# A change to a kernel

A Trainium2 kernel in raw Bass. Each change is traced through the code before it is run; then its result is given, and at the end why.

## The inputs

From the reference program:

~~~python
D_MODEL = 1024
BATCH = 1
SEQ = 512
DEPTH = 1
DEC_BATCH = 8
DEC_SEQ = 1
PAST_LEN = 4096
PAGE_SIZE = 128
RET_HEADS = 4
RET_QK_DIM = D_MODEL // 16
RET_V_DIM = D_MODEL // 8
RET_WIDTH = RET_HEADS * RET_V_DIM
CHUNK = 128
ROPE_BASE = 10000.0
POOL_WINDOWS = (2, 4, 8, 16)
POOL_GROUPS = len(POOL_WINDOWS)
POOL_WIDTH = D_MODEL - RET_WIDTH
POOL_GROUP_DIM = POOL_WIDTH // POOL_GROUPS
POOL_BUF = max(POOL_WINDOWS) - 1
Q_W = RET_HEADS * RET_QK_DIM
K_W = RET_HEADS * RET_QK_DIM
V_W = RET_WIDTH
G_W = RET_WIDTH
IN_WIDTH = Q_W + K_W + V_W + G_W + POOL_WIDTH
SPLITS = [Q_W, Q_W + K_W, Q_W + K_W + V_W, Q_W + K_W + V_W + G_W]
MIX_WIDTH = RET_WIDTH + POOL_WIDTH
N_EXPERTS = 64
TOP_K = 8
N_EXPERT_GROUPS = 8
TOP_GROUPS = 4
EXPERT_DIM = D_MODEL // 4
SHARED_DIM = EXPERT_DIM
ROUTE_SCALE = 2.5
MOE_BLOCK = 1024
EPS = 1e-6
kernel_name = 'hybrid_retention_pool_moe_step'
_drawn_inputs = setup_inputs
def setup_inputs(seed: int = 0) -> dict:
    key = jax.random.key(seed)
    ks = jax.random.split(key, 28)
    f32 = jnp.float32
    def nrm(k, shape, scale):
        return jax.random.normal(k, shape, f32) * scale
    return {
        'x_prompt': nrm(ks[0], (BATCH, SEQ, D_MODEL), 1.0),
        'x_sample': nrm(ks[1], (DEC_BATCH, DEC_SEQ, D_MODEL), 1.0),
        'c_prompt': nrm(ks[2], (BATCH, D_MODEL), 1.0),
        'c_sample': nrm(ks[3], (DEC_BATCH, D_MODEL), 1.0),
        'state_ret': nrm(ks[4], (DEPTH, DEC_BATCH, RET_HEADS, RET_QK_DIM, RET_V_DIM), 1.0),
        'state_pool': nrm(ks[5], (DEPTH, DEC_BATCH, POOL_BUF, POOL_WIDTH), 1.0),
        'norm1': 1.0 + nrm(ks[6], (DEPTH, D_MODEL), 0.02),
        'norm2': 1.0 + nrm(ks[7], (DEPTH, D_MODEL), 0.02),
        'norm_f': 1.0 + nrm(ks[8], (D_MODEL,), 0.02),
        'w_ada': nrm(ks[9], (DEPTH, D_MODEL, 6 * D_MODEL), 0.02),
        'b_ada': nrm(ks[10], (DEPTH, 6 * D_MODEL), 0.02),
        'w_in': nrm(ks[11], (DEPTH, D_MODEL, IN_WIDTH), D_MODEL ** -0.5),
        'w_out': nrm(ks[12], (DEPTH, MIX_WIDTH, D_MODEL), MIX_WIDTH ** -0.5),
        'w_pool': nrm(ks[13], (DEPTH, POOL_GROUPS, POOL_GROUP_DIM, POOL_GROUP_DIM), POOL_GROUP_DIM ** -0.5),
        'pool_scale': 1.0 + nrm(ks[14], (DEPTH, POOL_WIDTH), 0.1),
        'w_router': nrm(ks[15], (DEPTH, D_MODEL, N_EXPERTS), D_MODEL ** -0.5),
        'router_bias': nrm(ks[16], (DEPTH, N_EXPERTS), 0.01),
        'w_exp_gate': nrm(ks[17], (DEPTH, N_EXPERTS, D_MODEL, EXPERT_DIM), D_MODEL ** -0.5),
        'w_exp_up': nrm(ks[18], (DEPTH, N_EXPERTS, D_MODEL, EXPERT_DIM), D_MODEL ** -0.5),
        'w_exp_down': nrm(ks[19], (DEPTH, N_EXPERTS, EXPERT_DIM, D_MODEL), EXPERT_DIM ** -0.5),
        'w_sh_gate': nrm(ks[20], (DEPTH, D_MODEL, SHARED_DIM), D_MODEL ** -0.5),
        'w_sh_up': nrm(ks[21], (DEPTH, D_MODEL, SHARED_DIM), D_MODEL ** -0.5),
        'w_sh_down': nrm(ks[22], (DEPTH, SHARED_DIM, D_MODEL), SHARED_DIM ** -0.5),
    }
def setup_inputs(seed=0):
    import zlib
    import numpy as np
    out = dict(_drawn_inputs(seed))
    spreads = {}
    factors = {}
    for name, (base, spread) in spreads.items():
        noise = np.random.default_rng([zlib.crc32(name.encode()), seed]).standard_normal(out[name].shape)
        drawn = base * np.exp(spread * noise) if base else spread * noise
        out[name] = __import__('jax').numpy.asarray(drawn.astype(out[name].dtype))
    for name, factor in factors.items():
        out[name] = (out[name] * factor).astype(out[name].dtype)
    return out
~~~

## The kernel

This version passes the check below. Parts that the changes do not touch are left out, as marked.

~~~python
from contextlib import ExitStack
import numpy as np
import concourse.bass as bass
from concourse import mybir
F32 = mybir.dt.float32
BF16 = mybir.dt.bfloat16
I32 = mybir.dt.int32
ALU = mybir.AluOpType
ACT = mybir.ActivationFunctionType
AX_X = mybir.AxisListType.X
ds = bass.ds
P = 128
D = 1024
KD = D // P
SEQ = 512
NS = 8
NTOK = SEQ + NS
NT = 5
# ... lines 19 to 25 left out
PAD = 16
NE = 64
EF = 256
EPS = 1e-6
NCH = 12
# ... lines 31 to 169 left out
    put("before", np.tile((np.arange(8)[None, :] < np.arange(8)[:, None]).reshape(1, 64), (P, 1)))
# ... lines 171 to 185 left out
    def __init__(self, eng, sem, start=0):
        self.eng, self.sem, self.start, self.n = eng, sem, start, 0
# ... lines 188 to 195 left out
def build(nc, I, O):
    ctx = ExitStack()
    with ctx:
        def sem(name):
            return ctx.enter_context(nc.semaphore(name))
        arena = ctx.enter_context(nc.sbuf_tensor("arena", [P, ARENA], F32))
# ... lines 202 to 222 left out
        mod = view(mod_at, (6 * D,))
        bcA_at, bcB_at, bcG_at = place(D), place(D), place(D)
        bcA, bcB, bcG = (view(a, (D,)) for a in (bcA_at, bcB_at, bcG_at))
# ... lines 226 to 229 left out
        M = place(4 * NTOK + 4 * (PAD + NTOK) + 4 * NTOK + 8 * NTOK)
# ... lines 231 to 233 left out
        def const(name, n=None, rows=P):
            n = C_SIZES[name] if n is None else n
            at = CST + C_AT[name]
            if name in LATE:
                at = LATE_AT + C_AT[name] - C_W
            return arena[0:rows, at:at + n]
# ... lines 240 to 250 left out
        gT = view(M, (4, NTOK))
        uT = view(M + 4 * NTOK, (4, PAD + NTOK))
        pT = view(M + 4 * NTOK + 4 * (PAD + NTOK), (4, NTOK))
        catT = view(M + 8 * NTOK + 4 * (PAD + NTOK), (8, NTOK))
        xg = view(M, (2, D))
# ... lines 256 to 312 left out
        scores = view(small_route, (NT, NE))
# ... lines 314 to 357 left out
        tablef = view(bcA_at, (2, NITEM), rows=1)
        g2_sample = bcB[0:NS, :]
# ... lines 360 to 365 stand in the diff
        s_ada, s_bada = [sem(f"ada_in{i}") for i in range(4)], sem("ada_bias_in")
        s_wgu, s_wqkv, s_wout = sem("w_gu_in"), sem("w_qkv_in"), sem("w_out_in")
# ... lines 368 to 370 left out
        s_adam, s_modv = sem("ada_products"), sem("mod_rows")
        s_ssq, s_var, s_std = sem("x_squares"), sem("x_var"), sem("x_std")
        s_bcm, s_bcs = sem("broadcast_products"), sem("broadcast_in_sbuf")
        s_hb, s_hTm, s_hTs = sem("h_rows"), sem("hT_done"), sem("hT_in_sbuf")
        s_gum, s_gsig, s_gv, s_uv = sem("gu_products"), sem("g_sigmoid"), sem("g_silu"), sem("u_in_sbuf")
        s_qkvm, s_vs, s_rot, s_kd = sem("qkv_products"), sem("v_in_sbuf"), sem("qk_rotated"), sem("k_decayed")
# ... lines 377 to 387 stand in the diff
        s_h2, s_h2T, s_h2Ts = sem("h2_rows_made"), sem("h2T_done"), sem("h2T_in_sbuf")
        s_rm, s_scr, s_msk, s_posm = sem("router_products"), sem("scores"), sem("chosen"), sem("slot_sums")
# ... lines 390 to 401 left out
        s_x3, s_fs, s_fv, s_fsd, s_out = (sem(n) for n in ("x3", "x3_squares", "x3_var", "x3_std", "out_rows"))
# ... lines 403 to 409 stand in the diff
            n = int(np.prod(dims))
            v = bank[i][0:rows, 0:n]
            if len(dims) == 2:
                v = v.rearrange("p (a b) -> p a b", b=dims[1])
            elif len(dims) == 3:
                v = v.rearrange("p (a b c) -> p a b c", b=dims[1], c=dims[2])
            return v
        def wait_y_free(eng, n, before):
            if before is not None:
# ... lines 419 to 426 stand in the diff
            return mod[0:rows, n * D:(n + 1) * D]
# ... lines 428 to 430 left out
        def _(sp):
# ... lines 432 to 440 left out
            sp.dma_start(mod[0:9, :], I["b_ada"][0].partition_broadcast(9)).then_inc(s_bada, 16)
            sp.dma_start(nrm[:, 0, :], I["norm1"][0].partition_broadcast(9)).then_inc(s_nrm, 16)
            sp.dma_start(nrm[:, 1, :], I["norm2"][0].partition_broadcast(9)).then_inc(s_nrm, 16)
# ... lines 444 to 465 left out
            sp.wait_ge(s_modv, 6)
# ... lines 467 to 473 left out
            sp.wait_ge(s_gum, 16)
# ... lines 475 to 484 stand in the diff
            sp.wait_ge(s_stv, 16)
# ... lines 486 to 491 left out
            sp.wait_ge(s_pc, 8)
            sp.dma_start(w_rt, I["w_router"][0].rearrange("(p k) e -> p k e", k=KD)).then_inc(s_rt, 16)
            for a in range(2):
                dst = O["ret_s"][0].rearrange("s (a b) d v -> a b d s v", b=2)
                for b in range(2):
                    sp.dma_start(dst[a, b], S0[64 * b:64 * b + 64, :, a, :]).then_inc(s_store, 16)
# ... lines 498 to 502 left out
            sp.wait_ge(s_cat, NT)
# ... lines 504 to 512 left out
            def load_gate_up(e, q):
                for i in range(2):
                    sp.dma_start(gu_w[q][:, i].unsqueeze(1), eg[i][:, ds(e, 1)]).then_inc(s_guw[q], 16)
            def load_down(e, q):
                sp.dma_start(dn_w[q].unsqueeze(1), ed[:, ds(e, 1)]).then_inc(s_dnw[q], 16)
# ... lines 518 to 523 left out
            sp.wait_ge(s_wo, NT)
            for n in range(2):
# ... lines 526 to 535 stand in the diff
            early = [expert(LOADS[n][0]) for n in (3, 4)]
            store_shared(2)
# ... lines 538 to 554 left out
            sp.dma_start(bcA, I["norm_f"].partition_broadcast(P)).then_inc(s_nf, 16)
# ... lines 556 to 574 left out
            for i, t in enumerate(END_ORDER):
                sp.wait_ge(s_out, i + 1)
                dst = O["y_p"][0, t * P:(t + 1) * P, :] if t < 4 else O["y_s"].rearrange("b s d -> (b s) d")
                sp.dma_start(dst, yin[0:ROWS[t], t, :]).then_inc(s_ost, 16)
# ... lines 579 to 582 left out
        def _(pool):
# ... lines 584 to 587 left out
            ins.then_inc(s_pad, 1)
# ... lines 589 to 591 left out
            pool.wait_ge(s_pad, 1)
# ... lines 593 to 595 left out
            for g, w in enumerate(POOL_W):
# ... lines 597 to 604 left out
                last.then_inc(s_pool, 1)
                pool.wait_ge(s_pool, g + 1)
# ... lines 607 to 615 stand in the diff
            pool.dma_start(sums[NTOK + 512:2 * NTOK, :], xg[0:NS, 0, :]).then_inc(s_zst, 16)
            pool.wait_ge(s_sca, 16)
# ... lines 618 to 620 left out
            def gather(w, par):
# ... lines 622 to 627 left out
                pool.indirect_dma_start(out=xg[:, par, :], out_offset=None, in_=h2_dram,
# ... lines 629 to 665 left out
        def _(pe):
            mm = pe.matmul
# ... lines 668 to 674 left out
            def ada_rows(c):
                pe.wait_ge(s_ada[c % 4], 16 * (c // 4 + 1))
                if c >= 2:
                    pe.wait_ge(s_modv, c if c >= 10 else c - 1)
                for h in range(2):
                    for j in range(4):
                        k = 2 * j + h
                        ins = mm(bank[ADA_BANK[c]][32 * j:32 * j + 9, :], csT[:, k, :], ada[c][:, k, :],
                                 start=(h == 0), stop=(h == 1), tile_position=(0, 32 * j))
                ins.then_inc(s_adam, 1)
            def sample_product(b, left, right, n, k, last):
                for j in range(4):
                    ins = mm(bank[b][32 * j:32 * j + NS, 0:n], left, right[:, k, j * n:(j + 1) * n],
                             start=(k == 0), stop=(k == last), tile_position=(0, 32 * j))
# ... lines 689 to 697 stand in the diff
            pe.wait_ge(s_modv, 2)
            broadcast(1, 0)
            ada_rows(3)
            pe.wait_ge(s_modv, 4)
            broadcast(0, 1)
            def transposes(src, rows, banks, done):
                sv = src.rearrange("p (q k) -> p k q", k=KD)
                for k in range(KD):
                    b = bv(banks[k // 4], 4, rows)
# ... lines 707 to 713 left out
            pe.wait_ge(s_bcs, 4)
# ... lines 715 to 729 left out
            def qkv(t, part):
                if part == 0:
                    if t == 0:
                        pe.wait_ge(s_wqkv, 16)
                        pe.wait_ge(s_uv, 8)
                        pe.wait_ge(s_bcs, 4)
                    if t >= 2:
                        pe.wait_ge(s_rot, t - 1)
                        pe.wait_ge(s_vs, t - 1)
                b = 2 * (t % 2)
                R = ROWS[t]
                for k in (2 * part, 2 * part + 1):
                    if t == 4:
                        ins = sample_product(b, hT[:, k, tcols(4)], w_qkv, 256, k, KD - 1)
                    for f in range(2 if t < 4 else 0):
                        ins = mm(bank[b + f][0:R, :], hT[:, k, tcols(t)], w_qkv[:, k, f * 512:(f + 1) * 512],
                                 start=(k == 0), stop=(k == KD - 1))
                if part == 3:
                    ins.then_inc(s_qkvm, 1)
            def qk_transposes(t):
# ... lines 750 to 756 stand in the diff
                for j in range(4):
                    ins = pe.transpose(b[:, j, :], qk_sb[0:R, t % 2, j * P:(j + 1) * P], ident[0:R, 0:R])
                ins.then_inc(s_qkT, 1)
            def retention_scores(t):
                pe.wait_ge(s_kTs, t + 1)
                pe.wait_ge(s_qTz, t + 1)
                pe.wait_ge(s_ul, 1)
                for h in range(H):
                    ins = mm(bank[5][:, h * P:(h + 1) * P], kT[:, h // 2, :], qTz[:, h, :], start=True, stop=True)
                ins.then_inc(s_scm, 1)
            def retention_out(t):
                pe.wait_ge(s_sc, t + 1)
                pe.wait_ge(s_vs, t + 1)
                pe.wait_ge(s_qTd, t + 1)
                if t >= 1:
                    pe.wait_ge(s_stv, 4 * t)
                    pe.wait_ge(s_on, t)
                for h in range(H):
                    o = bank[6][:, h * P:(h + 1) * P]
                    mm(o, scT[:, h, :], v_sb[:, t % 2, h * P:(h + 1) * P], start=True, stop=(t == 0))
                    if t >= 1:
                        ins = mm(o, qTd[:, h, :], St[:, h // 2, :], start=False, stop=True)
                pe.wait_ge(s_kd, t + 1)
                pe.wait_ge(s_p8s, 1)
                for a in range(2):
                    ins = mm(bank[7][:, a * 256:(a + 1) * 256], kd[:, a * P:(a + 1) * P],
                             v_sb[:, t % 2, a * 256:(a + 1) * 256], start=True, stop=True)
                ins.then_inc(s_o, 1)
            def o_transposes(t):
                R = ROWS[t]
                pe.wait_ge(s_on, t + 1)
                if t == 4:
# ... lines 789 to 795 stand in the diff
            qkv(0, 0)
            for g in range(4):
# ... lines 798 to 802 left out
            for part in range(1, 4):
                qkv(0, part)
            pe.wait_ge(s_p8, 1)
            pe.wait_ge(s_modv, 10)
            b = bv(7, 4, NS)
# ... lines 808 to 810 left out
            def outer(i):
                a, s4 = i // 2, i % 2
                if i == 0:
                    pe.wait_ge(s_k8, 1)
                    pe.wait_ge(s_rot, 5)
                    pe.wait_ge(s_vs, 5)
# ... lines 817 to 819 left out
                for j in range(4):
                    for b in range(2):
                        h = 2 * a + b
                        ins = mm(bank[4 + i % 2][64 * b:64 * b + 64, j * P:(j + 1) * P],
                                 kd8[:, 4 * s4 + j, h * 64:(h + 1) * 64], v_sb[0:NS, 0, h * P:(h + 1) * P],
                                 start=True, stop=True, tile_position=(0, 64 * b))
                ins.then_inc(s_outer, 1)
# ... lines 827 to 833 stand in the diff
                                 start=(s == 0), stop=(s == NS - 1), tile_position=(0, 32 * h))
                ins.then_inc(s_o, 1)
            def pool_product(i):
                g, f = i // 2, i % 2
                if i == 0:
                    pe.wait_ge(s_p8s, 1)
# ... lines 840 to 877 stand in the diff
                R = ROWS[t]
                if t >= 2:
                    pe.wait_ge(s_x2, 2 * (t - 1))
                for k in range(KD):
                    if t == 4:
                        ins = sample_product(b, catT[:, k, tcols(4)], w_out, 256, k, KD - 1)
                    for f in range(2 if t < 4 else 0):
                        ins = mm(bank[b + f][0:R, :], catT[:, k, tcols(t)], w_out[:, k, f * 512:(f + 1) * 512],
                                 start=(k == 0), stop=(k == KD - 1))
                ins.then_inc(s_wo, 1)
            def h2_tile(t):
                R = ROWS[t]
                pe.wait_ge(s_h2, t + 1)
                if t >= 1:
# ... lines 892 to 900 stand in the diff
                    pe.wait_ge(s_rt, 16)
                    pe.wait_ge(s_on, 5)
                for k in range(KD):
                    ins = mm(bank[6 if t < 3 else 7][0:ROWS[t], t * NE:(t + 1) * NE], hT[:, k, tcols(t)], w_rt[:, k, :],
                             start=(k == 0), stop=(k == KD - 1))
# ... lines 906 to 912 stand in the diff
            out_tile(1)
# ... lines 914 to 919 left out
            o_transposes(4)
            pe.wait_ge(s_cat, NT)
# ... lines 922 to 926 left out
            def gate_up(xT, cols, gb, part):
                out = bv(gb, 2, EF)
                for k in range(4 * part, 4 * part + 4):
                    for c, m, q in cols:
                        ins = mm(out[c:c + m], xT[:, k, c:c + m], gu_w[q][:, :, k, :],
# ... lines 932 to 960 left out
            def shared_gu(n, part):
                if part == 0:
                    pe.wait_ge(s_h2Ts, n + 1)
                    if n == 0:
                        pe.wait_ge(s_shw, 48)
                        pe.wait_ge(s_x2, 8)
                    if n >= 2:
                        pe.wait_ge(s_a, n - 1)
                if n < 4:
                    gate_up(hT[:, :, tcols(n)], [(0, P, 2)], n % 2, part)
                    return
                for k in range(4 * part, 4 * part + 4):
                    for j in range(4):
                        ins = mm(bank[0][32 * j:32 * j + NS, 0:P], hT[:, k, tcols(4)],
# ... lines 975 to 982 left out
            h2_tile(4)
# ... lines 984 to 991 stand in the diff
            down(0, [(0, P, 2)], 0)
# ... lines 993 to 995 left out
            for t in range(NT):
                for j in range(t + 1):
                    ins = mm(bank[7][:, t * NE:(t + 1) * NE], ones16 if j < t else tri16, msk[:, j, :],
                             start=(j == 0), stop=(j == t))
            for t in range(NT):
                mm(bank[7][0:NE, 320:321], msk[:, t, :], ones16[:, 0:1], start=(t == 0), stop=(t == NT - 1))
            for t in range(NT):
                ins = mm(bank[7][0:NE, 321:385], ones16[:, 0:NE], msk[:, t, :], start=(t == 0), stop=(t == NT - 1))
            ins.then_inc(s_posm, 1)
            shared_gu(2, 0)
# ... lines 1006 to 1012 stand in the diff
                pe.wait_ge(s_ovx, 1)
                pe.wait_ge(s_erank, 1)
                mm(bank[4][0:NE, 385:386], const("tri", NE, rows=NE), cnt[:, 1:2], start=True, stop=True).then_inc(s_ovm, 1)
            def listed_rows():
                pe.wait_ge(s_ovw, 1)
                at, NO = 8 + NE, NITEM - 4
                mm(bank[4][0:1, at:at + NO], const("ecol", rows=NE), ov_w[:, 0, :], start=True, stop=True)
                mm(bank[4][0:1, at + NO:at + 2 * NO], const("ones", 1, rows=NE), ov_w[:, 1, :], start=True, stop=True)
                mm(bank[4][0:1, at + 2 * NO:at + 2 * NO + 1], cnt[:, 1:2], const("ones", 1, rows=NE),
                   start=True, stop=True).then_inc(s_tm, 1)
            def select(w, par, tiles):
# ... lines 1024 to 1026 left out
                for c, m, g in tiles:
                    for t in range(NT):
                        ins = mm(bank[7][c:c + m, 0:6], sel[par][:, t, c:c + m], info[par][g][:, t, :],
# ... lines 1030 to 1099 left out
        def _(act):
            A = nc.scalar.activation
            ch = Chain(act, s_ap)
            act.wait_ge(s_c, 32)
            A(c_sg, c_sb, ACT.Sigmoid).then_inc(s_sig_c, 1)
            act.wait_ge(s_csT, 1)
            A(csT.rearrange("p k c -> p (k c)"), bank[0][:, 0:72], ACT.Copy).then_inc(s_csTs, 1)
# ... lines 1107 to 1113 stand in the diff
                act.wait_ge(s_x[t], 16)
                A(hT.rearrange("p k n -> p (k n)")[0:ROWS[t], 0:D], x_sb[0:ROWS[t], t, :], ACT.Square,
# ... lines 1116 to 1118 left out
            A(rstd[:, 0:NT], rstd[:, 0:NT], ACT.Sqrt).then_inc(s_std, 1)
            broadcast_copies(1, bcB)
            def hT_copies(R, t, done, dm, banks=(4, 5)):
                act.wait_ge(dm, t + 1)
                for i in range(2):
                    ins = A(hT[:, 4 * i:4 * i + 4, tcols(t)], bv(banks[i], 4, R), ACT.Copy)
# ... lines 1125 to 1127 left out
            for i in range(16):
# ... lines 1129 to 1131 left out
                if n < 4:
                    A(gT[:, n, f * HALF:(f + 1) * HALF], b, ACT.Sigmoid).then_inc(s_gsig, 1)
                else:
                    A(uT[:, n - 4, PAD + f * HALF:PAD + (f + 1) * HALF], b, ACT.Copy).then_inc(s_uv, 1)
            def v_copy(t):
                R = ROWS[t]
                act.wait_ge(s_qkvm, t + 1)
                if t >= 2:
                    act.wait_ge(s_o, t - 1)
                if t == 4:
                    ch.do(A(v_sb[0:NS, 0, 0:256], bank[0][64:64 + NS, 0:256], ACT.Copy))
                    A(v_sb[0:NS, 0, 256:512], bank[0][96:96 + NS, 0:256], ACT.Copy).then_inc(s_vs, 1)
                    return
                A(v_sb[0:R, t % 2, :], bank[2 * (t % 2) + 1][0:R, :], ACT.Copy).then_inc(s_vs, 1)
            def qkT_copies(t):
# ... lines 1147 to 1153 left out
                ch.do(A(qz[0:64, :, 0, 0:R], b[0:64, 0:2, :], ACT.Copy))
                A(qz[64:128, :, 1, 0:R], b[64:128, 0:2, :], ACT.Copy).then_inc(s_qTz, 1)
                A(kT[:, :, 0:R], b[:, 2:4, :], ACT.Copy).then_inc(s_kTs, 1)
            act.wait_ge(s_u8m, 1)
            A(u8, bank[4][0:NS, :], ACT.Copy).then_inc(s_u8, 1)
            act.wait_ge(s_ulm, 1)
            A(hb[0:BUF, 1, 0:512], bank[5][0:BUF, :], ACT.Copy).then_inc(s_ul, 1)
            act.wait_ge(s_zero_q, 1)
            v_copy(0)
            act.wait_ge(s_p8m, 1)
            A(pT[:, :, SEQ:NTOK], bv(7, 4, NS), ACT.Copy).then_inc(s_p8s, 1)
            def pool_copy(i):
                g, f = i // 2, i % 2
                if i == 0:
                    act.wait_ge(s_wpool, 32)
                    act.wait_ge(s_pool, 4)
                act.wait_ge(s_pm, i + 1)
                A(catT[:, 4 + g, f * HALF:(f + 1) * HALF], bank[POOL_BANKS[i]][:, 0:HALF], ACT.Copy,
# ... lines 1172 to 1193 stand in the diff
            A(ones16, const("ones"), ACT.Copy)
            A(tri16, const("tri"), ACT.Copy).then_inc(s_ones, 1)
            for t in range(NT):
                R = ROWS[t]
                act.wait_ge(s_x2, 2 * t + 2)
                A(squares[0:R, :], x_sb[0:R, t, :], ACT.Square, accum_out=ss[0:R, t:t + 1]).then_inc(s_ssq2, 1)
                act.wait_ge(s_var2, t + 1)
                A(rstd[0:R, t:t + 1], rstd[0:R, t:t + 1], ACT.Sqrt).then_inc(s_std2, 1)
                if t == 1:
                    act.wait_ge(s_lv, 5)
# ... lines 1204 to 1210 stand in the diff
            def gate_sigmoid(n, R, par):
                act.wait_ge(s_gm, n + 1)
                if not (isinstance(n, int) and n < 2):
                    act.wait_ge(s_a, n - 1)
                if R == NS:
                    ch.do(A(act_sg[0:NS, par, 0:P], bank[par][0:NS, 0:P], ACT.Sigmoid))
                    A(act_sg[0:NS, par, P:EF], bank[par][32:32 + NS, 0:P], ACT.Sigmoid).then_inc(s_sg, 1)
                    return
                A(act_sg[0:R, par, :], bank[par][0:R, 0:EF], ACT.Sigmoid).then_inc(s_sg, 1)
            def aT_copy(n, R, par):
# ... lines 1221 to 1223 left out
                A(aT[:, par, :, 0:R], bank[6][:, 0:256].rearrange("p (k r) -> p k r", k=2)[:, :, 0:R],
                  ACT.Copy).then_inc(s_aTs, 1)
            def y_copy(n, R, par, before=None):
                act.wait_ge(s_dm, n + 1)
                wait_y_free(act, n, before)
                if R == NS:
                    ch.do(A(Y[0:NS, par, 0:256], bank[2][0:NS, 0:256], ACT.Copy))
                    A(Y[0:NS, par, 256:512], bank[2][32:32 + NS, 0:256], ACT.Copy).then_inc(s_ya, 1)
                    return
                A(Y[0:R, par, 0:512], bank[2][0:R, :], ACT.Copy).then_inc(s_ya, 1)
            def xT_copy(w, par):
# ... lines 1235 to 1237 left out
                for i in range(2):
                    ins = A(xgT[par][:, 4 * i:4 * i + 4, :], bv(4 + i, 4, P), ACT.Copy)
                    if i == 1:
                        ins.then_inc(s_xTs, 1)
            gate_sigmoid(0, P, 0)
# ... lines 1243 to 1249 stand in the diff
            aT_copy(1, P, 1)
            y_copy(1, P, 1)
# ... lines 1252 to 1269 left out
            for w in range(1, N_ST):
                item(w, w % 2)
                for r, q, before in LOADS:
                    if before is not None and before == w - 1:
                        e = act.value_load(erank[0:1, r:r + 1], min_val=0, max_val=NE - 1)
                        act.wait_ge(s_dm, NT + w)
                        act.dma_start(dn_w[q].unsqueeze(1), ed[:, ds(e, 1)]).then_inc(s_dnw[q], 16)
# ... lines 1277 to 1283 left out
            for i, t in enumerate(END_ORDER):
                R = ROWS[t]
                act.wait_ge(s_x3, i + 1)
                A(squares_end[0:R, :], x_sb[0:R, t, :], ACT.Square, accum_out=ss[0:R, t:t + 1]).then_inc(s_fs, 1)
                act.wait_ge(s_fv, i + 1)
                A(rstd[0:R, t:t + 1], rstd[0:R, t:t + 1], ACT.Sqrt).then_inc(s_fsd, 1)
        @blk.vector
        def _(dve):
# ... lines 1292 to 1294 left out
            V.memset(ss, 1.0).then_inc(s_init, 1)
# ... lines 1296 to 1299 left out
            def add_ada(c):
# ... lines 1301 to 1310 left out
                ins.then_inc(s_modv, 1)
            def variance(cols, squares_done, n, var_done, std_done, m):
                dve.wait_ge(squares_done, n)
                TS(rstd[:, cols], ss[:, cols], 1.0 / D, EPS, ALU.mult, ALU.add).then_inc(var_done, 1)
# ... lines 1315 to 1319 left out
            def h_rows(t, scale, shift, done, shift_broadcast=None):
# ... lines 1321 to 1323 left out
                if shift_broadcast is not None:
                    dve.wait_ge(s_bcs, shift_broadcast)
                TT(hb[0:R, t % 2, :], hb[0:R, t % 2, :], shift, ALU.add).then_inc(done, 1)
            dve.wait_ge(s_bcs, 2)
            dve.wait_ge(s_modv, 4)
# ... lines 1329 to 1346 left out
            V.memset(St, 0.0).then_inc(s_zero_q, 1)
            dve.wait_ge(s_zero_q, 1)
            def rotate(t):
# ... lines 1350 to 1370 left out
                if t < 4:
                    dve.wait_ge(s_rot, t + 1)
                    TT(kd.rearrange("p (h d) -> p h d", h=H), qk_sb[:, t % 2, 256:512].rearrange("p (h d) -> p h d", h=H),
                       const("kdec").unsqueeze(2).broadcast_to([P, H, QK]), ALU.mult).then_inc(s_kd, 1)
# ... lines 1375 to 1383 left out
            def o_norm_end(t):
# ... lines 1385 to 1389 left out
                for h in range(H):
                    ins = TS(on[0:R, h * P:(h + 1) * P], bank[6][0:R, h * P:(h + 1) * P], mv[0:R, h, 0:1], lrs[0:R, h:h + 1],
                             ALU.subtract, ALU.mult)
                    ch.do(ins) if h < 3 else ins.then_inc(s_on, 1)
# ... lines 1394 to 1400 stand in the diff
            for g, w in enumerate(POOL_W):
                c = slice(g * P, (g + 1) * P)
                ins = STT(out=psum8[:, c], in0=psum8[:, c], scalar=1.0 / w, in1=u8[:, c], op0=ALU.mult, op1=ALU.subtract)
                ch.do(ins) if g < 3 else ins.then_inc(s_p8, 1)
# ... lines 1405 to 1407 left out
            for t in range(4):
# ... lines 1409 to 1411 left out
                TT(qTd.rearrange("p (a b) i -> p a b i", b=2), qTz.rearrange("p (a b) i -> p a b i", b=2),
                   qdec.unsqueeze(2).broadcast_to([P, 2, 2, P]), ALU.mult).then_inc(s_qTd, 1)
                dve.wait_ge(s_scm, t + 1)
                TT(scT, bv(5, 4, P), dmat, ALU.mult).then_inc(s_sc, 1)
                if t == 3:
                    rotate(4)
                    dve.wait_ge(s_rot, 5)
                    dve.wait_ge(s_pool, 4)
                    TT(kd8, qk_sb[0:NS, 0, 256:512].unsqueeze(1).broadcast_to([NS, NS, 256]),
                       ident[0:NS, 0:NS].unsqueeze(2).broadcast_to([NS, NS, 256]), ALU.mult).then_inc(s_k8, 1)
                dve.wait_ge(s_o, t + 1)
                o_norm_start(t)
                if t >= 1:
                    dve.wait_ge(s_stv, 4 * t)
                for a in range(2):
                    for b in range(2):
                        r = slice(64 * b, 64 * b + 64)
                        STT(out=St[r, a, :], in0=St[r, a, :], scalar=gam[r, 0, a:a + 1],
                            in1=bank[7][r, a * 256 + b * P:a * 256 + (b + 1) * P], op0=ALU.mult, op1=ALU.add).then_inc(s_stv, 1)
# ... lines 1431 to 1437 stand in the diff
            def sample_states(which):
                dve.wait_ge(s_state, 64)
                for i in which:
# ... lines 1441 to 1443 left out
                    STT(out=s_new, in0=s_new, scalar=gam[:, 1, a:a + 1], in1=bv(4 + i % 2, 4, P),
                        op0=ALU.mult, op1=ALU.add).then_inc(s_snew, 1)
            def sample_norm():
# ... lines 1447 to 1451 left out
                ch.link(V.reciprocal(lrs[:, 0:1], lrs[:, 0:1]))
# ... lines 1453 to 1463 stand in the diff
            for t in range(NT):
                R = ROWS[t]
                dve.wait_ge(s_wo, t + 1)
                g1 = bcG if t < 4 else seg(2, NS)
# ... lines 1468 to 1474 left out
                for f in range(2):
                    c = slice(f * 512, (f + 1) * 512)
                    TT(x_sb[0:R, t, c], x_sb[0:R, t, c], wo_g[0:R, f, :], ALU.add).then_inc(s_x2, 1)
                variance(slice(t, t + 1), s_ssq2, t + 1, s_var2, s_std2, t + 1)
                ch.link(V.reciprocal(rstd[:, t:t + 1], rstd[:, t:t + 1]))
                if t >= 2:
                    dve.wait_ge(s_h2T, t - 1)
# ... lines 1482 to 1487 stand in the diff
                    add_ada(11)
                    sample_norm()
            dve.wait_ge(s_modv, NCH)
            dve.wait_ge(s_h2, NT)
            V.tensor_copy(g2_sample, seg(5, NS)).then_inc(s_g2s, 1)
# ... lines 1493 to 1554 left out
            TT(msk, rep, const("rowok").unsqueeze(2).broadcast_to([P, NT, NE]), ALU.mult).then_inc(s_msk, 1)
# ... lines 1556 to 1573 left out
            TS(perm, const("iota", NE, rows=NE), cnt[:, 4:5], None, ALU.is_equal).then_inc(s_perm, 1)
# ... lines 1575 to 1694 left out
            with dve.Fori(1, trips + 1) as i:
# ... lines 1696 to 1698 left out
                    item(w, j, 2)
                    choose_listed(w + 3, 1 - j, i * 4 + (2 + 2 * j))
# ... lines 1701 to 1707 stand in the diff
                y = yin[0:R, t, :]
                if t in END_DIRECT:
                    dve.wait_ge(s_yin[t], 16)
                    ch.link(TT(y, y, yin2[0:R, END_DIRECT.index(t), :], ALU.add))
                ch.link(TT(y, y, bcG if t < 4 else g2_sample, ALU.mult))
# ... lines 1713 to 1715 left out
            for i, t in enumerate(END_ORDER):
# ... lines 1717 to 1722 left out
                STT(out=yin[0:R, t, :], in0=x_sb[0:R, t, :], scalar=rstd[0:R, t:t + 1], in1=bcA[0:R, :],
# ... lines 1724 to 1729 left out
def kernel(**inputs):
# ... lines 1731 to 1733 left out
    arrays, I, O = {}, {}, {}
# ... lines 1735 to 1739 left out
        I[name] = nc.dram_tensor(f"in_{name}", a.shape, mybir.dt.from_np(a.dtype), kind="ExternalInput").ap()
    for name, shape in _OUTS.items():
        O[name] = nc.dram_tensor(f"out_{name}", shape, F32, kind="ExternalOutput").ap()
# ... lines 1743 to 1745 left out
~~~

## The check

Each version is built for the chip and then run in the instruction-level simulator with its race detector on. The run must end, and the outputs must be finite and agree with the reference within bounds. A version can fail by a data race, a semaphore race, a deadlock, NaN or inf, wrong values, a read of memory that it has not written, or a refusal by the build. The simulator fills memory that was never written with NaN and refuses most reads of bytes that still belong to an earlier tile.

## Change 1, to the kernel above

~~~diff
--- before.py
+++ after.py
@@ -360,6 +360,7 @@
         bank = [ctx.enter_context(nc.psum_tensor(f"bank{i}", [P, 512], F32)) for i in range(8)]
         h2_dram = nc.dram_tensor("h2_rows", (NTOK, D), F32).ap()
         sums = nc.dram_tensor("moe_sums", (2 * NTOK, D), F32).ap()
+        mod_dram = nc.dram_tensor("mod_row", (6 * D,), F32).ap()
         s_consts, s_ones = sem("other_constants_in"), sem("ones_made")
         s_const, s_c, s_nrm = sem("const_in"), sem("c_in"), sem("norms_in")
         s_x = [sem(f"x{t}_in") for t in range(NT)]
@@ -377,11 +378,11 @@
         s_qkT, s_kTs, s_qTz, s_qTd = sem("qkT_done"), sem("kT_in_sbuf"), sem("qT_in_sbuf"), sem("qT_decayed")
         s_scm, s_sc, s_o, s_stv = sem("scores_done"), sem("scores_decayed"), sem("o_done"), sem("state_updated")
         s_lv, s_ls, s_on, s_oT, s_cat = sem("o_var"), sem("o_std"), sem("o_normed"), sem("oT_done"), sem("cat_o")
-        s_pad, s_pool, s_pm, s_pc = sem("pads"), sem("pooled"), sem("pool_products"), sem("cat_p")
+        s_pad, s_pool, s_pm, s_pc = sem("pool_cleared"), sem("pooled"), sem("pool_products"), sem("cat_p")
         s_u8m, s_u8, s_ulm, s_ul = sem("u8_done"), sem("u8_in_sbuf"), sem("u_last_done"), sem("u_last_in_sbuf")
         s_p8, s_p8m, s_p8s = sem("p8_rows"), sem("p8T_done"), sem("p8T_in_sbuf")
         s_k8, s_qm, s_outer, s_snew = sem("k_spread"), sem("q_spread"), sem("outer_products"), sem("sample_states")
-        s_zero = sem("zeros")
+        s_mst, s_bcd = sem("mod_rows_stored"), sem("mod_broadcast_in")
         s_hbst = sem("pool_rows_stored")
         s_store, s_h2st = sem("stores"), [sem(f"h2_rows_stored{i}") for i in range(2)]
         s_wo, s_x2, s_ssq2, s_var2, s_std2 = sem("out_products"), sem("x2"), sem("x2_squares"), sem("x2_var"), sem("x2_std")
@@ -403,7 +404,7 @@
         s_ost = sem("out_stored")
         s_dp, s_dl, s_de = sem("vector_steps"), sem("vector_loop_steps"), sem("vector_end_steps")
         s_ap, s_pp = sem("scalar_steps"), sem("pool_steps")
-        s_init, s_zero_q, s_rzero = sem("sums_set"), sem("q_zeros"), sem("scores_set")
+        s_init, s_zero_q = sem("sums_set"), sem("q_zeros")
         def tcols(t):
             return slice(t * P, t * P + ROWS[t])
         def bv(i, *dims, rows=P):
@@ -419,8 +420,8 @@
                 eng.wait_ge(s_sca, before * 16 + 16)
             elif n >= 2:
                 eng.wait_ge(s_ysh[n % 2], 16 * ((n - 2) // 2 + 1))
-        POOL_BANKS = (1, 1, 1, 2, 5, 1, 2, 5)
-        POOL_FREE = (0, 1, 2, 0, 0, 3, 4, 5)
+        POOL_BANKS = (1, 3, 1, 3, 2, 1, 3, 2)
+        POOL_FREE = (0, 0, 1, 2, 0, 3, 4, 5)
         H1_BANKS = ((4, 5), (6, 0))
         ADA_BANK = (1, 2, 1, 2, 3, 7, 3, 7, 3, 7, 7, 7)
         def seg(n, rows):
@@ -475,10 +476,20 @@
             sp.dma_start(w_pool, I["w_pool"][0].rearrange("g c d -> c g d")).then_inc(s_wpool, 16)
             with nc.allow_non_contiguous_dma(reason="512 numbers, once"):
                 sp.dma_start(pscale, I["pool_scale"][0].rearrange("(g p) -> p g", p=P)).then_inc(s_wpool, 16)
+            def store_mod_row(a, b):
+                sp.dma_start(mod_dram[a * D:b * D].unsqueeze(0), mod[NS:NS + 1, a * D:b * D]).then_inc(s_mst, 16)
+            def load_mod_row(n, dst):
+                sp.dma_start(dst, mod_dram[n * D:(n + 1) * D].partition_broadcast(P)).then_inc(s_bcd, 16)
+            sp.wait_ge(s_modv, 10)
+            store_mod_row(2, 5)
             sp.wait_ge(s_u8, 1)
             sp.dma_start(O["pool_s"][0, :, BUF - 1, :], u8).then_inc(s_hbst, 16)
             sp.wait_ge(s_ul, 1)
             sp.dma_start(O["pool_p"][0, 0], hb[0:BUF, 1, 0:512]).then_inc(s_hbst, 16)
+            sp.wait_ge(s_p8, 1)
+            sp.wait_ge(s_mst, 16)
+            for n, dst in ((2, bcG), (4, bcA), (3, bcB)):
+                load_mod_row(n, dst)
             sp.wait_ge(s_qkvm, NT)
             sp.dma_start(w_out, I["w_out"][0].rearrange("(k p) n -> p k n", p=P)).then_inc(s_wout, 16)
             load_ada(10)
@@ -526,10 +537,14 @@
                 load_gate_up(n, FIRST_SLOTS[n])
                 load_down(n, FIRST_SLOTS[n])
             sp.wait_ge(s_h2, NT)
-            sp.wait_ge(s_bcs, 12)
+            sp.wait_ge(s_modv, NCH)
+            store_mod_row(5, 6)
             sp.wait_ge(s_g2s, 1)
+            sp.wait_ge(s_mst, 32)
             load_gate_up(2, FIRST_SLOTS[2])
             load_down(2, FIRST_SLOTS[2])
+            sp.wait_ge(s_x2, 2 * NT)
+            load_mod_row(5, bcG)
             store_shared(0)
             store_shared(1)
             sp.wait_ge(s_erank, 1)
@@ -607,9 +622,9 @@
             pool.wait_ge(s_wo, NT)
             pool.wait_ge(s_x2, 2 * NT)
             pool.wait_ge(s_ssq2, NT)
-            pool.memset(xg, 0.0).then_inc(s_zero, 1)
+            pool.memset(xg, 0.0).then_inc(s_pad, 1)
             pool.dma_start(rbias, I["router_bias"][0].partition_broadcast(P)).then_inc(s_sca, 16)
-            pool.wait_ge(s_zero, 1)
+            pool.wait_ge(s_pad, 2)
             for i in range(2):
                 at = NTOK + 256 * i
                 pool.dma_start(sums[at:at + 256, :].rearrange("(p a) d -> p a d", a=2), xg).then_inc(s_zst, 16)
@@ -689,9 +704,9 @@
                 return ins
             def broadcast(n, i):
                 for f in range(2):
-                    if 0 < i < 5:
+                    if i > 0:
                         pe.wait_ge(s_bcs, 2 * (i - 1) + f + 1)
-                    mm(bank[(3, 7)[f] if i < 5 else 4 + f][:, :], const("psel", rows=9), seg(n, 9)[:, f * 512:(f + 1) * 512],
+                    mm(bank[(3, 7)[f]][:, :], const("psel", rows=9), seg(n, 9)[:, f * 512:(f + 1) * 512],
                        start=True, stop=True).then_inc(s_bcm, 1)
             for c in range(3):
                 ada_rows(c)
@@ -750,7 +765,7 @@
                 R = ROWS[t]
                 pe.wait_ge(s_rot, t + 1)
                 if t >= 1:
-                    pe.wait_ge(s_cat, t)
+                    pe.wait_ge(s_cat, min(t, 3))
                 else:
                     pe.wait_ge(s_u8, 1)
                 b = bv(4, 4, R)
@@ -789,7 +804,7 @@
                     pe.wait_ge(s_h2Ts, 1)
                     pe.transpose(bank[4][:, 0:P], on[:, 0:P], ident).then_inc(s_oT, 1)
                     return
-                b = bv(4, 4, R)
+                b = bv(6 if t == 3 else 4, 4, R)
                 for h in range(H):
                     ins = pe.transpose(b[:, h, :], on[0:R, h * P:(h + 1) * P], ident[0:R, 0:R])
                 ins.then_inc(s_oT, 1)
@@ -827,7 +842,7 @@
             def sample_out():
                 pe.wait_ge(s_snew, 4)
                 pe.wait_ge(s_qm, 1)
-                pe.wait_ge(s_on, 4)
+                pe.wait_ge(s_cat, 4)
                 for s in range(NS):
                     for h in range(H):
                         ins = mm(bank[6][32 * h:32 * h + NS, 0:P], qTm[:, h, s * 8:(s + 1) * 8], S0[:, s, h // 2, :],
@@ -840,38 +855,35 @@
                     pe.wait_ge(s_pool, 4)
                     pe.wait_ge(s_wpool, 32)
                     pe.wait_ge(s_vs, 3)
-                if i == 3:
+                if i == 1:
+                    pe.wait_ge(s_vs, 4)
+                if i == 4:
                     pe.wait_ge(s_rot, 4)
-                    pe.wait_ge(s_vs, 4)
-                    pe.wait_ge(s_sc, 4)
                 if POOL_FREE[i]:
                     pe.wait_ge(s_pc, POOL_FREE[i])
                 mm(bank[POOL_BANKS[i]][:, 0:HALF], w_pool[:, g, :], pT[:, g, f * HALF:(f + 1) * HALF],
                    start=True, stop=True).then_inc(s_pm, 1)
-            for t in range(4):
+            for t in range(3):
                 qkv(t + 1, 0)
-                if t == 3:
-                    pool_product(0)
                 qk_transposes(t)
                 qkv(t + 1, 1)
-                if t == 3:
-                    pool_product(1)
                 retention_scores(t)
                 qkv(t + 1, 2)
-                if t == 3:
-                    qkv(4, 3)
-                    pool_product(2)
                 retention_out(t)
-                if t < 3:
-                    qkv(t + 1, 3)
-                    o_transposes(t)
+                qkv(t + 1, 3)
+                if t == 2:
+                    qkv(4, 0)
+                    qkv(4, 1)
+                o_transposes(t)
+            qkv(4, 2)
+            qkv(4, 3)
+            qk_transposes(3)
+            for i in range(3):
+                pool_product(i)
+            retention_scores(3)
             for i in range(3, 8):
                 pool_product(i)
-            pe.wait_ge(s_stv, 16)
-            broadcast(2, 2)
-            broadcast(4, 3)
-            o_transposes(3)
-            broadcast(3, 4)
+            retention_out(3)
             qk_transposes(4)
             def out_tile(t):
                 b = 2 * ((t + 1) % 2)
@@ -892,9 +904,7 @@
                     pe.wait_ge(s_h2Ts, t)
                 transposes(hb[0:R, t % 2, :], R, (4, 5), s_h2T)
             pe.wait_ge(s_pc, 8)
-            pe.wait_ge(s_bcs, 10)
-            pe.wait_ge(s_wout, 16)
-            pe.wait_ge(s_cat, 4)
+            pe.wait_ge(s_cat, 3)
             def router(t):
                 pe.wait_ge(s_h2Ts, t + 1)
                 if t == 0:
@@ -906,7 +916,9 @@
                 ins.then_inc(s_rm, 1)
             outer(0)
             outer(1)
+            pe.wait_ge(s_wout, 16)
             out_tile(0)
+            o_transposes(3)
             ada_rows(10)
             outer(2)
             outer(3)
@@ -984,8 +996,6 @@
             router(3)
             shared_gu(1, 0)
             router(4)
-            pe.wait_ge(s_modv, NCH)
-            broadcast(5, 5)
             pe.wait_ge(s_scr, 1)
             a_transposes(0, ROWS[0], 0)
             pe.wait_ge(s_x2, 10)
@@ -1006,7 +1016,7 @@
             a_transposes(1, ROWS[1], 1)
             down(1, [(0, P, 2)], 1)
             pe.wait_ge(s_perm, 1)
-            pe.wait_ge(s_bcs, 12)
+            pe.wait_ge(s_h2Ts, NT)
             mm(bank[4][0:1, 8:8 + NE], const("ecol", rows=NE), perm, start=True, stop=True).then_inc(s_erm, 1)
             shared_gu(2, 1)
             def listed_before():
@@ -1107,7 +1117,7 @@
             def broadcast_copies(i, dst):
                 for f in range(2):
                     act.wait_ge(s_bcm, 2 * i + f + 1)
-                    A(dst[:, f * 512:(f + 1) * 512], bank[(3, 7)[f] if i < 5 else 4 + f][:, :], ACT.Copy).then_inc(s_bcs, 1)
+                    A(dst[:, f * 512:(f + 1) * 512], bank[(3, 7)[f]][:, :], ACT.Copy).then_inc(s_bcs, 1)
             broadcast_copies(0, bcA)
             act.wait_ge(s_init, 1)
             for t in range(NT):
@@ -1172,22 +1182,14 @@
                   scale=pscale[:, g:g + 1]).then_inc(s_pc, 1)
             for t in range(4):
                 if t == 3:
-                    pool_copy(0)
+                    v_copy(4)
                 qkT_copies(t)
-                if t == 3:
-                    pool_copy(1)
-                    v_copy(4)
-                    pool_copy(2)
+                for i in range(8 if t == 3 else 0):
+                    pool_copy(i)
                 act.wait_ge(s_lv, t + 1)
                 A(lrs, lrs, ACT.Sqrt).then_inc(s_ls, 1)
                 if t < 3:
                     v_copy(t + 1)
-            for i in range(3, 8):
-                pool_copy(i)
-            act.wait_ge(s_p8, 1)
-            broadcast_copies(2, bcG)
-            broadcast_copies(3, bcA)
-            broadcast_copies(4, bcB)
             qkT_copies(4)
             act.wait_ge(s_rot, 5)
             act.wait_ge(s_consts, 16)
@@ -1204,7 +1206,7 @@
                     A(lrs[:, 0:1], lrs[:, 0:1], ACT.Sqrt).then_inc(s_ls, 1)
                 if t >= 1:
                     hT_copies(ROWS[t - 1], t - 1, s_h2Ts, s_h2T)
-            act.wait_ge(s_rzero, 1)
+            act.wait_ge(s_cat, NT)
             act.wait_ge(s_rm, 3)
             A(scores[:, 0:3, :].rearrange("p t e -> p (t e)"), bank[6][:, 0:3 * NE], ACT.Sigmoid).then_inc(s_scr, 1)
             hT_copies(NS, 4, s_h2Ts, s_h2T)
@@ -1243,7 +1245,6 @@
             act.wait_ge(s_rm, NT)
             for t in (3, 4):
                 A(scores[0:ROWS[t], t, :], bank[7][0:ROWS[t], t * NE:(t + 1) * NE], ACT.Sigmoid).then_inc(s_scr, 1)
-            broadcast_copies(5, bcG)
             aT_copy(0, P, 0)
             y_copy(0, P, 0)
             gate_sigmoid(1, P, 1)
@@ -1394,7 +1395,7 @@
             def gate_o(t):
                 R = ROWS[t]
                 dve.wait_ge(s_oT, t + 1)
-                TT(catT[:, 0:4, tcols(t)], bv(4, 4, R), gT[:, :, tcols(t)], ALU.mult).then_inc(s_cat, 1)
+                TT(catT[:, 0:4, tcols(t)], bv(6 if t == 3 else 4, 4, R), gT[:, :, tcols(t)], ALU.mult).then_inc(s_cat, 1)
             dve.wait_ge(s_u8, 1)
             ch.settle()
             ch.link(TT(psum8, psum8, u8, ALU.add))
@@ -1431,7 +1432,7 @@
                 o_norm_end(t)
                 if t < 3:
                     rotate(t + 1)
-                gate_o(t)
+                    gate_o(t)
             dve.wait_ge(s_qTz, 5)
             TT(qTm.rearrange("p h (s m) -> p h s m", m=8), qTz[:, :, 0:NS].unsqueeze(2).broadcast_to([P, H, 8, 8]),
                const("eye8").rearrange("p (s m) -> p s m", m=8).unsqueeze(1).broadcast_to([P, H, 8, 8]), ALU.mult).then_inc(s_qm, 1)
@@ -1453,11 +1454,10 @@
                 dve.wait_ge(s_oT, 4)
                 TS(on[:, 0:P], bank[6][:, 0:P], mv[:, 0, 0:1], lrs[:, 0:1], ALU.subtract, ALU.mult).then_inc(s_on, 1)
                 dve.wait_ge(s_oT, 5)
+                V.memset(scores, 0.0)
                 TT(catT[:, 0:4, tcols(4)], bv(4, 4, 32)[:, :, 0:NS], gT[:, :, tcols(4)], ALU.mult).then_inc(s_cat, 1)
-                dve.wait_ge(s_cat, NT)
-                V.memset(scores, 0.0).then_inc(s_rzero, 1)
             sample_states((0, 1))
-            dve.wait_ge(s_bcs, 10)
+            dve.wait_ge(s_bcd, 48)
             dve.wait_ge(s_modv, 10)
             dve.wait_ge(s_pm, 8)
             dve.wait_ge(s_hbst, 32)
@@ -1482,6 +1482,7 @@
                     dve.wait_ge(s_h2st[t % 2], 16 * (t // 2))
                 h_rows(t, bcA if t < 4 else seg(4, NS), bcB if t < 4 else seg(3, NS), s_h2)
                 if t == 0:
+                    gate_o(3)
                     add_ada(10)
                     sample_states((2, 3))
                 if t == 1:
@@ -1701,7 +1702,7 @@
                 assert loop[0].n == DVE_STEPS, loop[0].n
             y_copy(trips * 2 + (NT + N_ST - 1), P, 0, trips * 2 + (N_ST - 2))
             ch = Chain(dve, s_de)
-            dve.wait_ge(s_bcs, 12)
+            dve.wait_ge(s_bcd, 64)
             def x3_rows(t):
                 R = ROWS[t]
                 dve.wait_ge(s_y2[t], 16)
~~~

### Trace

1. Hunks in order.
 - `mod_dram`, a DRAM row of 6*D, is added.
 - `s_zero` and `s_rzero` go, `s_mst` and `s_bcd` come. `s_pad` takes a second use.
 - `POOL_BANKS`/`POOL_FREE` change to banks 1, 3, 2.
 - SP stores mod row 8 (segments 2..4), reloads it broadcast into bcG, bcA, bcB, and later does the same for segment 5 into bcG.
 - Pool memset now signals `s_pad`, waited at 2.
 - `broadcast` keeps only banks 3/7, and calls 2..5 are removed with their ACT copies.
 - `qk_transposes` waits `s_cat` at min(t, 3).
 - `o_transposes(3)`/`gate_o(3)` use bank 6 and move later.
 - `sample_out` waits `s_cat` 4.
 - The PE and ACT orders around t = 3 change.
 - The perm matmul waits `s_h2Ts` NT.
 - `scores` memset moves ahead of the tile-4 cat product, and ACT waits `s_cat` NT.
 - DVE waits `s_bcd` 48 and 64.

2. Is mod row 8 complete when stored? Each `add_ada(c)` ends with one `s_modv` increment, and NCH = 12 chunks cover 6*D = 6144 columns, so 512 each. At 10, columns 0..5119 exist: segments 0..4. The store takes 2048..5119. The store of segment 5 waits for 12. Samples are rows 0..7 by `seg(n, NS)` and `NS:NS+1` is the ninth row; the body of `psel` is not printed. The shapes agree: [1,3072] on both sides, then [128,1024] from a 1024-element broadcast.

3. DMA order. The Trainium skill (DMA page) says two DMAs on one queue are not ordered, so a DRAM read after write needs the full semaphore. First store: `sp.wait_ge(s_mst, 16)` before the loads. Second: `sp.wait_ge(s_mst, 32)` before `load_mod_row(5, bcG)`. Three loads give `s_bcd` 48, waited in full. The fourth is issued only after `s_x2` 10, which DVE reaches after its wait at 48, so no mixed increments can meet 48.

4. Can expert 2's weights overwrite mod during the store? `load_gate_up(2, ...)` follows `s_g2s` and `s_mst` 32, so if the slot lies there the read has landed.

5. Is bcG free for segment 5? Its readers are the `g1` products. All precede the `s_x2` increments of their tiles, and SP waits 2*NT = 10. For the first loads, bcA/bcB were last read by the first `h_rows`, which DVE runs before `rotate(0)` and the p8 step; SP waits `s_p8` 1. Whether another view lies in these three regions during attention sits in lines 256 to 312, left out. The removed ACT code also waited `s_p8` before bcG, but by its position it was later than `s_p8m`, and bcA/bcB were written after `s_stv` 16. This remains an open risk.

6. Can SP block? `s_modv` 10 needs ada 0..9. PE already needs it before `qkv(4)` completes, and `load_ada(10)` sits after `s_qkvm` NT with no hidden load between, so loads 0..9 precede the new wait. `s_p8` needs u8 from ACT and nothing SP issues later in the printed lines.

7. Pool banks. Product 0 writes bank 1 after `s_vs` 3 (v of tile 2). Product 1 writes bank 3 after `s_vs` 4. Product 2, bank 1, pc 1. Product 3, bank 3, pc 2. Product 4, bank 2, after `s_rot` 4. Products 5, 6, 7 on 1, 3, 2 wait pc 3, 4, 5, each the copy of products 2, 3, 4. All six reuses match. `qkv(4)` uses bank 0 alone.

8. Early `qkv(4,0)` in iteration 2: waits `s_rot` 3 and `s_vs` 3. `rotate(2)` and `v_copy(2)` run in DVE and ACT iterations 1, so both arrive. ACT's `v_copy(4)` waits `s_qkvm` 5 and `s_o` 3; `retention_out(2)` was the last reader of v slot 0, while tile 3 uses slot 1. PE issues `qkv(4,3)` before `qk_transposes(3)`, so ACT is not stuck. ACT then runs `qkT_copies(3)`, which releases `retention_scores(3)`, and the eight pool copies. DVE decays the scores, rotates tile 4, and waits `s_o` 4. No cycle forms.

9. Bank 4: `qk_transposes(3)` and `(4)` both wait `s_cat` 3, the read of `o_transposes(2)`. Tile 3's qk copies are behind `s_kTs` 4 and `s_qTz` 4 in `retention_scores(3)`. Outer(0) after `qkT_copies(4)` depends on lines 817 to 819; the removed waits (`s_bcs` 10, `s_cat` 4) never covered that copy either, as ACT made it after the broadcasts.

10. Bank 6: `o_transposes(3)` waits `s_on` 4, after the DVE reads of the o rows. `gate_o(3)` waits `s_oT` 4. The next writer, `sample_out`, waits `s_cat` 4. Router needs `s_on` 5, later again. DVE order at t = 0 is h_rows, gate_o(3), add_ada(10), states 2 and 3; PE order is out_tile(0), o_transposes(3), ada_rows(10), outer(2), outer(3). They match, so no deadlock.

11. Bank 7 lost `pe.wait_ge(s_stv, 16)`. Does `ada_rows(10)` race the last St update? PE has passed `s_on` 4, and DVE issues the four St updates before `o_norm_end(3)`. The skill calls VectorE's queue strict FIFO, though its DRAIN is no visibility fence. This code already leans on last-instruction signals: `s_on` comes only from h = 3 while h < 3 also read bank 6. That closes it as far as the detector's known behaviour shows.

12. Does every out_tile see its cat columns? out_tile(0..2) need `s_cat` 3. out_tile(3) waits `s_x2` 4, and tile 1's adds follow `gate_o(3)` on DVE. out_tile(4) is not printed, but `pe.wait_ge(s_cat, NT)` stands after `o_transposes(4)`.

13. Scores memset before the cat product: could scores overlap gT? `xg` covers M..M+2047 and Pool zeroes it after `s_x2` 10, around when scores are in use, while gT spans 2080 floats. An overlap with gT would clash with xg save in 32 floats. ACT's `s_cat` NT follows the memset on the same queue.

14. Perm matmul in bank 4: with broadcast 5 gone, the previous use is h2 transposes of tile 4, copied out before `s_h2Ts` 5. `s_pad`: the pads give 1, the memset 2, both on Pool. Remaining `s_bcs` waits ask for at most 4, and two broadcasts give 4.

15. Weighing: counts, banks and orders close. The riskiest new access is the early DMA into bcG/bcA/bcB, closed for known readers by `sp.wait_ge(s_p8, 1)` and `dve.wait_ge(s_bcd, 48)`. A hidden alias there would be a data race. The forecast is a pass.

Verdict before the run: it passes the check (chance of passing: 77 in 100).

### Result

The version failed with a data race.

~~~text
RaceCondition: Single-core race (core 0)
READ(arena) without proper synchronization with prior op WRITE(arena) which is DVE instruction #224, but this READ is only synchronized with DVE instructions through #223.
Prior Instruction I-7993 : DVE Memset wait:S[oT_done]>=5 out=[dt.float32@arena_set+26141:[[53200, 128], [1, 320]]] mode=Const constant=0 
Current Instruction I-7994 : DVE TensorTensor out=[dt.float32@arena_set+30909:[[53200, 128], [520, 4], [1, 8]]] in=[dt.float32@bank4_set:[[512, 128], [32, 4], [1, 8]], dt.float32@arena_set+24605:[[53200, 128], [520, 4], [1, 8]]] op=AluOpType.mult  update:S[cat_o]++1
~~~

## Trying a fix

The prior write, DVE #224, is the `scores` memset at 26141, 320 wide: 26141 to 26460. The current TensorTensor reads the sample columns of `gT` from 24605, four groups of 8 at step 520. The last group is 26165 to 26172, inside the memset. `gT` starts at 24605 - 512 = 24093 and is 2080 wide, ending 32 floats past the start of `scores`. Step 13 met these 32 floats but dismissed them. Moving `V.memset(scores, 0.0)` ahead of the product set this off; a wait between them would still multiply zeros. The repair must clear only after the product has finished, and here it also tells ACT of the clear itself. A sixth `s_cat` increment does this without restoring `s_rzero`. No other printed clear was moved ahead of its readers.

~~~diff
--- before.py
+++ after.py
@@ -1207,5 +1207,5 @@
                 if t >= 1:
                     hT_copies(ROWS[t - 1], t - 1, s_h2Ts, s_h2T)
-            act.wait_ge(s_cat, NT)
+            act.wait_ge(s_cat, NT + 1)
             act.wait_ge(s_rm, 3)
             A(scores[:, 0:3, :].rearrange("p t e -> p (t e)"), bank[6][:, 0:3 * NE], ACT.Sigmoid).then_inc(s_scr, 1)
@@ -1455,6 +1455,7 @@
                 TS(on[:, 0:P], bank[6][:, 0:P], mv[:, 0, 0:1], lrs[:, 0:1], ALU.subtract, ALU.mult).then_inc(s_on, 1)
                 dve.wait_ge(s_oT, 5)
-                V.memset(scores, 0.0)
                 TT(catT[:, 0:4, tcols(4)], bv(4, 4, 32)[:, :, 0:NS], gT[:, :, tcols(4)], ALU.mult).then_inc(s_cat, 1)
+                dve.wait_ge(s_cat, NT)
+                V.memset(scores, 0.0).then_inc(s_cat, 1)
             sample_states((0, 1))
             dve.wait_ge(s_bcd, 48)
~~~

The fifth `s_cat` increment ends the last read of `gT`, and DVE waits for it before clearing `scores`. ACT writes the scores only after the sixth. Waits for `NT` elsewhere stay sound, since the sixth increment is ordered after the five they count. The semaphore total is unchanged. The remaining risk is a later fault of the original change, such as the reload of `bcG` or a bank reuse in left-out lines, which this race would have hidden. Chance of passing: 82 in 100.

The patched version passed the check.

The run confirms that the race is gone and that the change's later bank orders and row loads pass with it; the patched version was not run on a chip. The patch cures the fault: the gate is read before it is cleared. It gives up only the moved memset and the removed DVE wait; the loss of `s_rzero` and the rest of the change stay. No other printed place needs the same repair.

## Why change 1 failed

The deciding rule comes from the message: the product is synchronized only through the DVE instruction before the memset. The Trainium skill's VectorE page agrees that program order and DRAIN do not make a same-engine read after write safe.

Before the change the product came first, `dve.wait_ge(s_cat, NT)` followed it, and only then came the memset, with `s_rzero` to tell ACT.

The order is wrong for a chip too. Whether the read sees zeros, stale values or a mix is not run, but even a perfectly ordered memset leaves zeros as head 3's gate for the eight samples.

The trace in hindsight. Step 13 asked the right question and closed it wrongly. The 32 floats that it set aside are the last columns of head 3 and contain all eight of tile 4's.

Its other argument, that ACT's `s_cat` NT follows the memset, concerns ACT and orders nothing between two DVE instructions. Its `xg` argument rightly narrows a possible overlap with `gT` to the last 32 floats, but it does not exclude those.

`scores` is a view at `small_route`, whose value is set in left-out lines, but the diff deletes `dve.wait_ge(s_cat, NT)`, a wait by DVE on its own product directly before the memset. That points to a read which must finish before the write. Step 13 never asked what the deleted wait was for.

Step 7 miscounts: products 2, 3, 5, 6 and 7 reuse a bank behind `s_pc`, five rather than six. Product 4 is the first on bank 2 and waits for `s_rot`. Step 5's possible alias named no fault; the patched version keeps those loads. Step 15's claim that the orders close rests on step 13 and falls with it.

To carry over. When a change moves a write, such as a memset, ahead of an instruction and drops the same-engine wait that stood between them, treat that wait as a sign that they may share bytes, and compare the regions down to the last column that the moved-past instruction reads or writes.
